# A change to a kernel

A Trainium2 kernel in raw Bass. Each change is traced through the code before it is run; then its result is given, and at the end why.

## The inputs

From the reference program:

~~~python
D_MODEL = 1024
BATCH = 1
SEQ = 128
DEPTH = 1
DEC_BATCH = 1
DEC_SEQ = 512
PAST_LEN = 256
GRID_W = 64
D_MIX = D_MODEL
D_LRU = D_MIX // 2
LRU_BLOCKS = 8
LRU_BW = D_LRU // LRU_BLOCKS
LRU_C = 8.0
CONV_W = 4
CONV_LEFT = 2
D_HGRN = D_MIX - D_LRU
HG_HEADS = 4
HG_DK = D_HGRN // HG_HEADS
HG_DV = D_HGRN // HG_HEADS
CHUNK = 16
N_EXPERTS = 16
EC_CAPACITY_FACTOR = 2
D_EXPERT = D_MODEL
N_MOD = 6
IN_SIZES = (D_LRU, D_LRU, D_HGRN, D_HGRN, D_HGRN, D_HGRN, D_HGRN)
D_IN = sum(IN_SIZES)
EPS = 1e-6
kernel_name = "hybrid_rglru_hgrn2_ec_moe_diffusion_step"
_drawn_inputs = setup_inputs
def setup_inputs(seed: int = 0) -> dict:
    key = jax.random.key(seed)
    ks = jax.random.split(key, 32)
    f32 = jnp.float32
    nrm = lambda k, shape, s: jax.random.normal(k, shape, f32) * s
    u = jax.random.uniform(ks[14], (DEPTH, 2, D_LRU), f32, minval=0.9, maxval=0.999)
    a0 = u ** (1.0 / LRU_C)
    return {
        "x_prompt": nrm(ks[0], (BATCH, SEQ, D_MODEL), 1.0),
        "x_sample": nrm(ks[1], (DEC_BATCH, DEC_SEQ, D_MODEL), 1.0),
        "state_lru": nrm(ks[2], (DEC_BATCH, DEPTH, 2, D_LRU), 0.5),
        "state_hgrn": nrm(ks[3], (DEC_BATCH, DEPTH, 2, HG_HEADS, HG_DK, HG_DV), 0.5),
        "c": nrm(ks[4], (DEC_BATCH, D_MODEL), 1.0),
        "c_ctx": nrm(ks[5], (D_MODEL,), 1.0),
        "w_ada": nrm(ks[6], (DEPTH, D_MODEL, N_MOD * D_MODEL), 0.5 * D_MODEL ** -0.5),
        "b_ada": nrm(ks[7], (DEPTH, N_MOD * D_MODEL), 0.01),
        "norm_mix": 1.0 + nrm(ks[8], (DEPTH, D_MODEL), 0.02),
        "w_in": nrm(ks[9], (DEPTH, D_MODEL, D_IN), D_MODEL ** -0.5),
        "conv_w": nrm(ks[10], (DEPTH, CONV_W, D_LRU), CONV_W ** -0.5),
        "conv_b": nrm(ks[11], (DEPTH, D_LRU), 0.01),
        "lru_wa": nrm(ks[12], (DEPTH, 2, LRU_BLOCKS, LRU_BW, LRU_BW), LRU_BW ** -0.5),
        "lru_ba": nrm(ks[13], (DEPTH, 2, D_LRU), 0.01),
        "lru_wx": nrm(ks[15], (DEPTH, 2, LRU_BLOCKS, LRU_BW, LRU_BW), LRU_BW ** -0.5),
        "lru_bx": nrm(ks[16], (DEPTH, 2, D_LRU), 0.01),
        "lru_lambda": jnp.log(a0) - jnp.log1p(-a0),
        "norm_lru": 1.0 + nrm(ks[17], (DEPTH, D_LRU), 0.02),
        "hgrn_gamma": nrm(ks[18], (2, DEPTH + 1, D_HGRN), 0.5),
        "norm_hgrn": 1.0 + nrm(ks[19], (DEPTH, HG_DV), 0.02),
        "w_out": nrm(ks[20], (DEPTH, D_MIX, D_MODEL), D_MIX ** -0.5),
        "norm_ffn": 1.0 + nrm(ks[21], (DEPTH, D_MODEL), 0.02),
        "w_router": nrm(ks[22], (DEPTH, D_MODEL, N_EXPERTS), D_MODEL ** -0.5),
        "w_gate": nrm(ks[23], (DEPTH, N_EXPERTS, D_MODEL, D_EXPERT), D_MODEL ** -0.5),
        "w_up": nrm(ks[24], (DEPTH, N_EXPERTS, D_MODEL, D_EXPERT), D_MODEL ** -0.5),
        "w_down": nrm(ks[25], (DEPTH, N_EXPERTS, D_EXPERT, D_MODEL), D_EXPERT ** -0.5),
        "norm_final": 1.0 + nrm(ks[26], (D_MODEL,), 0.02),
    }
def setup_inputs(seed=0):
    import zlib
    import numpy as np
    out = dict(_drawn_inputs(seed))
    spreads = {}
    factors = {'state_lru': 4.627,
     'state_hgrn': 8.0,
     'norm_mix': 3.513,
     'lru_ba': 8.0,
     'lru_bx': 8.0,
     'norm_lru': 8.0,
     'norm_hgrn': 8.0,
     'norm_ffn': 7.726,
     'norm_final': 2.785}
    for name, (base, spread) in spreads.items():
        noise = np.random.default_rng([zlib.crc32(name.encode()), seed]).standard_normal(out[name].shape)
        drawn = base * np.exp(spread * noise) if base else spread * noise
        out[name] = __import__('jax').numpy.asarray(drawn.astype(out[name].dtype))
    for name, factor in factors.items():
        out[name] = (out[name] * factor).astype(out[name].dtype)
    return out
~~~

## The kernel

This version passes the check below. Parts that the changes do not touch are left out, as marked.

~~~python
import numpy as np
import concourse.bass as bass
from concourse import mybir
from contextlib import ExitStack
F32 = mybir.dt.float32
I32 = mybir.dt.int32
U32 = mybir.dt.uint32
ALU = mybir.AluOpType
ACT = mybir.ActivationFunctionType
AX = mybir.AxisListType
P = 128
D = 1024
KT = D // P
TS, TP = 512, 128
T = TS + TP
NT = T // P
# ... lines 17 to 22 left out
NE = 16
CS, CP = 2 * TS // NE, 2 * TP // NE
CE = CS + CP
PAIRS = NE // 2
# ... lines 27 to 64 left out
FILL = []
# ... lines 66 to 75 left out
def program(nc, x_prompt, x_sample, state_lru, state_hgrn, c, c_ctx, w_ada, b_ada, norm_mix, w_in,
# ... lines 77 to 79 left out
    h_rows = nc.dram_tensor("h_rows", [T, D], F32).ap()
# ... lines 81 to 83 left out
    with ctx:
# ... lines 85 to 87 left out
        def sem(name):
            return ctx.enter_context(nc.semaphore(name))
# ... lines 90 to 93 left out
        reg_c = sb("reg_c", [P, 6400])
        reg_d = sb("reg_d", [P, 5120])
        reg_e = sb("reg_e", [P, 2048])
        o_sum = sb("o_sum", [P, T])
        state_out = sb("state_out", [P, P])
        ident = sb("ident", [P, P])
        causal = sb("causal", [P, P], I32)
        ones = sb("ones", [P, P])
# ... lines 102 to 120 left out
        sp = sb("sp", [P, 6, 8])
# ... lines 122 to 127 left out
        stat = sb("stat", [P, 4, NT])
# ... lines 129 to 138 left out
        pa = [ps("pa0"), ps("pa1")]
        p45, p67 = ps("p45"), ps("p67")
        hT = reg_a[:, :].rearrange("p (k t) -> p k t", k=KT)
        acc = reg_a[:, :].rearrange("p (i d) -> p i d", i=NT)
# ... lines 143 to 156 left out
        wbd = reg_e[:, :].rearrange("p (g d j e) -> p g d j e", g=2, d=2, j=LT)
        cum = reg_c[:, 0:T]
        lf = reg_c[:, T:2 * T]
        kk = reg_c[:, 2 * T:3 * T]
        W = [reg_c[:, (3 + m) * T:(4 + m) * T] for m in range(7)]
        k_tok = lf[:, 0:512]
        raw = [[reg_d[:, s * 2560 + m * T:s * 2560 + (m + 1) * T] for m in range(4)] for s in range(2)]
        scT = reg_e[:, 0:T]
        causal3 = causal[:, :].unsqueeze(1).to_broadcast([P, 3, P])
        v_tok = reg_e[:, T:2 * T]
        s0 = [reg_e[:, 1280 + b * P:1280 + (b + 1) * P] for b in range(2)]
        s123 = [reg_e[:, 1536 + b * P:1536 + (b + 1) * P] for b in range(3)]
        g1r = [reg_c[:, (4 + g) * D:(5 + g) * D] for g in range(2)]
        g2r = reg_c[:, 4 * D:5 * D]
        y_tmp = reg_c[:, 2 * D:3 * D]
        dump = [o_sum[:, 0:512], reg_e[:, 1280:1792]]
        h_tok = [reg_c[:, (1 - b) * D:(2 - b) * D] for b in range(2)]
# ... lines 174 to 176 left out
        affT = reg_e[0:NE, 0:T]
        val_h = [reg_e[0:NE, 640 + 64 * b:704 + 64 * b] for b in range(2)]
        idx_h = [reg_e[0:NE, 768 + 64 * b:832 + 64 * b].bitcast(U32) for b in range(2)]
        idf_h = [reg_e[0:NE, 896 + 64 * b:960 + 64 * b] for b in range(2)]
        first = reg_e[0:NE, 1024:1088].bitcast(I32)
        gate_p = hn[:, 0:LT * P]
        val_s = reg_e[0:NE, 1088:1152]
        val_p = reg_e[0:NE, 1152:1168]
        idx_p = reg_e[0:NE, 1168:1184].bitcast(U32)
        idf_p = reg_e[0:NE, 1184:1232]
        slots_in_s, slots_in_p = pa[1][:, 0:512], pa[1][:, 512:1024]
        count_row = reg_e[:, 512:512 + T]
        g2q = o_sum[:, 0:512]
        which = reg_d[:, 2 * D:2 * D + T]
        out_q = reg_d[:, 2 * D + T:2 * D + T + 512]
        row_f = sp[:, 0:2, 0]
# ... lines 193 to 198 stand in the diff
            return p67[:, P:P + NE] if i < NT - 1 else pa[1][:, 896:896 + NE]
        def affT_in(i):
            return p67[0:NE, 512:512 + P] if i < NT - 1 else pa[1][0:NE, 768:768 + P]
        def fours(x):
            h = x.shape[1] // 512
            if h == 1:
                return x.rearrange("p (q k) -> p k q", k=4)
            return x.rearrange("p (h q k) -> p h k q", h=h, k=4)
        def in_fours(x):
            h = x.shape[1] // 512
            if h == 1:
                return x.rearrange("p (k q) -> p k q", k=4)
            return x.rearrange("p (h k q) -> p h k q", h=h, k=4)
        xsT = reg_b[:, 0:KT * P].rearrange("p (k n) -> p k n", k=KT)
# ... lines 213 to 218 left out
        spare = {("g", 0, 0): [reg_d[:, 0:D], reg_d[:, D:2 * D], reg_d[:, 4 * D:5 * D], reg_c[:, 3 * D:4 * D]],
                 ("u", 1, 1): [reg_a[:, k4 * D:(k4 + 1) * D] for k4 in range(4)],
                 ("d", 0, 0): [hT_p[:, :, :].rearrange("p k t -> p (k t)"), reg_d[:, 3 * D:4 * D], reg_c[:, 2 * D:3 * D],
                               reg_a[:, 4 * D:5 * D]],
                 ("d", 0, 1): [reg_c[:, 5 * D:6 * D], reg_d[:, 2 * D:3 * D], reg_e[:, 0:D], reg_e[:, D:2 * D]]}
        x_raw = reg_d[:, 0:KT * (P + 32)].rearrange("p (k n) -> p k n", k=KT)
        xg_s = reg_c[:, 0:D]
        xg_p = reg_c[0:32, D:2 * D]
        out_s = reg_c[:, 2 * D:3 * D]
        out_p = reg_c[:, 3 * D:4 * D]
        four = [pa[0], pa[1], p45, p67]
# ... lines 230 to 249 left out
        s_zero, zeroed = sem("gate_weights_zeroed"), sem("zeroed_by_vector")
# ... lines 251 to 259 left out
        act_step, dve_step, pool_step = sem("act_step"), sem("dve_step"), sem("pool_step")
# ... lines 261 to 281 left out
        st_dma = sem("state_stored")
        hsq, hn_ps, hlog, hstd, hy = sem("head_squares"), sem("head_norm_sums"), sem("head_norm_log"), sem("head_norm_rstd"), sem("head_y_done")
        lst_ps, lst_done = sem("lru_state_turned"), sem("lru_state_row")
        s_xre, rows_in_s, g2_in = sem("x_reloaded"), sem("rows_loaded"), sem("g2_rows_loaded")
# ... lines 286 to 292 stand in the diff
        wrs_done, rb_ps, rb_done = sem("router_scaled"), sem("router_bias_sums"), sem("router_bias")
        topk_s, topk_p = sem("sample_topk_done"), sem("prompt_topk_done")
        slots_ps, rows_s_done, rows_p_done = sem("slots_ps"), sem("sample_slots_done"), sem("prompt_slots_done")
        nf_in = sem("norm_final_loaded")
        acc_store = [sem("sample_residual_stored"), sem("prompt_residual_stored")]
        g_s, g_p = sem("sample_rows_gathered"), sem("prompt_rows_gathered")
        xs_ps, xs_done, xp_ps, xp_done = sem("xs_turned"), sem("xs_ready"), sem("xp_turned"), sem("xp_ready")
# ... lines 300 to 347 left out
        def _(sp_eng):
            for i in range(NT):
                src = x_sample[0, i * P:(i + 1) * P, :] if i < NT - 1 else x_prompt[0]
                sp_eng.dma_start(x_tok[:, i, :], src).then_inc(s_x[i], 16)
            def mixed(c):
                s = SLOT_OF[("ada", c)][0]
                for g in range(2):
                    sp_eng.dma_start(ring[:, s, :, 2 * P * g:2 * P * g + 2 * P], w_mix_v[:, :, g, c, :]).then_inc(loaded[s], 16)
            def first_columns(a, b, done):
                s = SLOT_OF[("in", IN_XR)][0]
                sp_eng.dma_start(ring[:, s, a:b, :], w_in_v[:, a:b, IN_XR * 512:(IN_XR + 1) * 512]).then_inc(done, 16)
# ... lines 359 to 364 left out
            for what, s in LOADS[1 + MIXED:]:
                kind, i = what
                turn = SLOT_OF[what][1]
                if turn:
                    sp_eng.wait_ge(freed[s], turn)
                src = {"ada": w_ada_v, "in": w_in_v, "out": w_out_v}[kind][:, :, i * 512:(i + 1) * 512]
                sp_eng.dma_start(ring[:, s], src).then_inc(loaded[s], 16)
# ... lines 372 to 375 left out
            def head_load(m, kh, e):
                s, turn = chunk(m, kh, e, True)
                sp_eng.wait_ge(freed[s], turn)
                sp_eng.dma_start(wide[:, s], expert_rows(0, m, kh, e)).then_inc(loaded[s], 16)
            def spare_row(what, k4, done):
                sp_eng.dma_start(spare[what][k4].unsqueeze(1), expert_rows(0, *what)[:, k4:k4 + 1, :]).then_inc(done, 16)
# ... lines 382 to 384 left out
            sp_eng.wait_ge(hy, HEADS)
# ... lines 386 to 388 left out
            sp_eng.wait_ge(ht_ps, NT - 1)
            sp_eng.wait_ge(pool_step, NT + 2)
            sp_eng.wait_ge(ss2, NT - 1)
            sp_eng.wait_ge(acc_store[0], 16 * (NT - 1))
            for k4 in range(4):
                spare_row(("u", 1, 1), k4, loaded[SLOTS])
# ... lines 395 to 401 stand in the diff
            for k4 in range(4):
                sp_eng.dma_start(wide[:, s, k4:k4 + 1], expert_rows(0, *QUARTERS)[:, k4:k4 + 1, :]).then_inc(loaded[s], 16)
            sp_eng.wait_ge(spare_rows, 16 * 4)
            sp_eng.wait_ge(y_ps, 2 * NT)
            sp_eng.wait_ge(lg_ps, NT - 1)
            for k4 in range(2):
                spare_row(("d", 0, 0), k4, spare_rows)
# ... lines 409 to 415 stand in the diff
            spare_row(("d", 0, 0), 3, spare_rows)
            sp_eng.wait_ge(lg_ps, NT)
            spare_row(("d", 0, 1), 1, spare_rows)
            sp_eng.wait_ge(slots_ps, 2)
            for k4 in range(2, 4):
                spare_row(("d", 0, 1), k4, spare_rows)
            for e in range(2):
                head_load("d", 1, e)
            with sp_eng.Fori(1, PAIRS) as i:
                for m, kh, e in PAIR_LOADS:
                    s, turn = chunk(m, kh, e)
                    sp_eng.wait_ge(freed[s], i * 2 + turn)
                    sp_eng.dma_start(wide[:, s], expert_rows(i, m, kh, e)).then_inc(loaded[s], 16)
            sp_eng.dma_start(nf_row, norm_final.partition_broadcast(P)).then_inc(nf_in, 16)
            for e in range(2):
                for kind in range(2):
                    sp_eng.wait_ge(added[e][kind], 16 * (PAIRS - 1))
            for i in range(NT):
                sp_eng.dma_start(acc[:, i, :], sum_rows[i * P:(i + 1) * P, :]).then_inc(back, 16)
            for i in range(NT):
                sp_eng.wait_ge(f_y, i + 1)
                dst = y_sample[0, i * P:(i + 1) * P, :] if i < NT - 1 else y_prompt[0]
                sp_eng.dma_start(dst, acc[:, i, :]).then_inc(y_dma, 16)
            sp_eng.wait_ge(y_dma, NT * 16)
        @block.gpsimd
        def _(pool):
            nc.gpsimd.memset(eps[:, :], EPS).then_inc(s_consts, 1)
            nc.gpsimd.memset(ident[:, :], 0.0).then_inc(pool_step, 1)
            nc.gpsimd.memset(ones[:, :], 1.0).then_inc(s_consts, 1)
            pool.wait_ge(pool_step, 1)
            nc.gpsimd.affine_select(out=ident[:, :], in_=ident[:, :], compare_op=ALU.not_equal, fill=1.0, base=0,
                                    pattern=[[-1, P]], channel_multiplier=1).then_inc(s_consts, 1)
            nc.gpsimd.memset(causal[:, :], 1).then_inc(pool_step, 1)
            pool.wait_ge(pool_step, 2)
            nc.gpsimd.affine_select(out=causal[:, :], in_=causal[:, :], compare_op=ALU.is_ge, fill=0.0, base=0,
                                    pattern=[[1, P]], channel_multiplier=-1).then_inc(s_consts, 1)
            nc.gpsimd.memset(reg_e[:, :], 0.0).then_inc(s_zero, 1)
            pool.wait_ge(s_zero, 1)
# ... lines 454 to 469 left out
            nc.gpsimd.tensor_copy(hT_p[:, :, :], hT[:, :, TS:T]).then_inc(pool_step, 1)
# ... lines 471 to 479 left out
                    pool.dma_start(new_state_hgrn[0, 0, (u - 1) % 2, (u - 1) // 2], state_out[:, :]).then_inc(st_dma, 16)
                if u == UNITS - 1:
                    pool.wait_ge(rows_cp, 1)
                    pool.dma_start(mod_rows.rearrange("r (k q) -> (r k) q", q=P), row_turn[:, :]).then_inc(rows_st, 16)
# ... lines 484 to 489 stand in the diff
            for n in range(2):
                for g in range(2):
                    pool.dma_start(x_mod[:, n, g, :].rearrange("p (h k) -> p h k", h=2),
                                   mod_rows[4 + 2 * n + g].rearrange("(h p k) -> p h k", h=2, k=4)).then_inc(rows_in_s, 16)
            def rows_out(i):
                pool.wait_ge(h_ready, i + 1)
                if i >= 2:
                    pool.wait_ge(h_store[i % 2], 16 * (i // 2))
                nc.gpsimd.tensor_tensor(in_fours(h_tok[i % 2]), fours(acc[:, i, :]),
                                        stat[:, 3, i:i + 1].unsqueeze(2).unsqueeze(3).to_broadcast([P, 2, 4, P]), ALU.mult).then_inc(pool_step, 1)
                pool.wait_ge(pool_step, 4 + i)
                pool.dma_start(h_rows[i * P:(i + 1) * P, :], h_tok[i % 2]).then_inc(h_store[i % 2], 16)
            for i in range(NT - 1):
                rows_out(i)
            pool.wait_ge(empty[0], N_USE // 2 + 1)
            pool.wait_ge(gr_y, LT)
            nc.gpsimd.tensor_tensor(yT[:, 0:LT, TS:T], yT[:, 0:LT, TS:T], gate_p.rearrange("p (j t) -> p j t", j=LT),
                                    ALU.mult).then_inc(gr_y, 1)
            def gather_s(i):
                pool.indirect_dma_start(xg_s, None, h_rows[0:TS, :], bass.IndirectOffsetOnAxis(row_s[:, i:i + 1], 0)).then_inc(g_s, 16)
            def gather_p(i):
                pool.indirect_dma_start(xg_p, None, h_rows, bass.IndirectOffsetOnAxis(row_p[:, i:i + 1], 0)).then_inc(g_p, 16)
            pool.wait_ge(rows_s_done, 1)
# ... lines 513 to 531 stand in the diff
                    pool.wait_ge(xr_done, i + 1)
                    gather_s(i + 2)
                    gather_p(i + 2)
                if i == 0:
# ... lines 536 to 540 left out
                pool.indirect_dma_start(sum_rows, bass.IndirectOffsetOnAxis(row_s[0:CS, i:i + 1], 0), out_s[0:CS, :], None,
                                        compute_op=ALU.add).then_inc(added[0][0], 16)
                pool.wait_ge(added[0][0], 16 * (i + 1))
                pool.indirect_dma_start(sum_rows, bass.IndirectOffsetOnAxis(row_b[:, i:i + 1], 0), out_s[CS:2 * CS, :], None,
                                        compute_op=ALU.add).then_inc(added[1][0], 16)
                pool.wait_ge(out_done, 3 * i + 6)
                pool.indirect_dma_start(sum_rows, bass.IndirectOffsetOnAxis(row_p[0:CP, i:i + 1], 0), out_p[0:CP, :], None,
                                        compute_op=ALU.add).then_inc(added[0][1], 16)
                pool.wait_ge(added[0][1], 16 * (i + 1))
                pool.indirect_dma_start(sum_rows, bass.IndirectOffsetOnAxis(row_b[0:CP, 8 + i:9 + i], 0), out_p[32:32 + CP, :], None,
                                        compute_op=ALU.add).then_inc(added[1][1], 16)
                pool.wait_ge(added[1][0], 16 * (i + 1))
# ... lines 553 to 559 stand in the diff
            def mm(out, lhsT, rhs, start=True, stop=True, **kw):
                return nc.tensor.matmul(out, lhsT, rhs, start=start, stop=stop, **kw)
            def wait_load(what):
                s, turn = SLOT_OF[what]
# ... lines 564 to 570 left out
            def project_sample(item, ks=range(KT)):
# ... lines 572 to 575 left out
                for k in ks:
                    r = mm(pa[n % 2][:, 0:TS], ring[:, s, k, j * P:(j + 1) * P], hT[:, k, 0:TS], k == 0, k == KT - 1)
                if g == IN_GR and ks[-1] == KT - 1:
                    r.then_inc(full, 1)
            def project_prompt(item):
# ... lines 581 to 584 left out
                for k in range(KT):
                    r = mm(pa[n % 2][:, TS:T], ring[:, s, k, j * P:(j + 1) * P], hT[:, k, TS:T], k == 0, k == KT - 1)
# ... lines 587 to 605 left out
            def ada_turn(at):
                pe.wait_ge(adr_done, ada_round(at))
                if at < MIXED:
                    nc.tensor.transpose(ada_at(at, 1), ada_sb[:, (at % 2) * P:(at % 2 + 1) * P], ident[:, :]).then_inc(ada_ps, 1)
# ... lines 610 to 662 left out
            def lru_sum():
# ... lines 664 to 666 left out
                mm(p45[:, TS:T], ones[:, :], sq[0][:, TS:T]).then_inc(ln_ps, 1)
                nc.tensor.transpose(p67[0:8, 0:P], lru_last[:, :, :].rearrange("p d j -> p (d j)"), ident[:, :]).then_inc(lst_ps, 1)
            def head_norm(h):
# ... lines 670 to 672 left out
                mm(p45[:, TS:T], ones[:, :], hn[:, TS:T]).then_inc(hn_ps, 1)
# ... lines 674 to 740 left out
            def gate_prompt(a, b):
                s = SLOT_OF[("in", IN_GR)][0]
                if a == 0:
                    pe.wait_ge(pool_step, 3)
                    pe.wait_ge(y_free, 6)
# ... lines 746 to 762 left out
            def y_sums(i, a, b):
                m = N_USE + i
                for n in range(a, b):
                    half, at = n // KT, n % KT
                    s = SLOT_OF[("out", half)][0]
                    if at == 0:
# ... lines 769 to 771 left out
                        else:
                            pe.wait_ge(y_free, 2 * (i - 2) + half + 1)
# ... lines 774 to 785 left out
            nc.tensor.transpose(p67[:, P:P + N_MODT], prow[0:N_MODT, P:2 * P], ident[0:N_MODT, 0:N_MODT]).then_inc(pe_cols, 1)
# ... lines 787 to 799 left out
            nc.tensor.transpose(p67[:, N_ONCE:N_PARAM], lrow[0:nl, :], ident[0:nl, 0:nl]).then_inc(pe_late, 1)
# ... lines 801 to 845 left out
            for u in range(UNITS):
                fill = FILL[u]
# ... lines 848 to 858 left out
                if u == 6:
                    pe.wait_ge(mods_done, 5)
                    pe.wait_ge(hlog, u // 2)
                    nc.tensor.transpose(p45[0:64, 896:1024], row_cols[:, :, :, :].rearrange("p n g k -> p (n g k)"),
                                        ident[:, :]).then_inc(rows_ps, 1)
# ... lines 864 to 912 left out
            def logits_add(i):
                pe.wait_ge(rb_done, 3 + i)
                mm(logits_in(i), part[i % 2], stack[:, :]).then_inc(lg_ps, 1)
            def aff_turn(i):
# ... lines 917 to 919 left out
                nc.tensor.transpose(affT_in(i), aff[:, i % 2, :], ident[:, :]).then_inc(at_ps, 1)
# ... lines 921 to 960 left out
            mm(p45[:, 0:512], ident[:, :], reg_b[:, 0:512])
            pe.wait_ge(topk_s, 1)
            pe.wait_ge(y_free, 2 * (NT - 1))
            for m, src in enumerate((idf_h[1], val_s)):
                for odd in range(2):
                    mm(slots_in_s[64 * odd:64 * odd + 64, 8 * m:8 * m + 8], src, ident[0:NE, odd:NE:2])
            mm(slots_in_s[0:CS, 16:24], idf_h[1], ident[0:NE, 1:NE:2]).then_inc(slots_ps, 1)
# ... lines 968 to 973 stand in the diff
                for q in range(4):
                    r = mm(slots_in_p[32 * q:32 * q + CP, 16:24], val_p, ident[0:NE, q % 2:NE:2])
                r.then_inc(slots_ps, 1)
            def turn_rows():
                pe.wait_ge(g_s, 16)
# ... lines 979 to 987 stand in the diff
                if i == NT - 1:
                    pe.wait_ge(fin_add, 2)
                for half in range(2):
                    cols = slice(512 * half, 512 * half + 512)
                    pe.wait_ge(out_done, 3 * PAIRS + (1 + half if i < 3 else 3))
                    if i < NT - 1:
                        r = mm(dst[:, cols], which[:, i * P:(i + 1) * P], out_s[:, cols])
                    else:
                        rows = slice(64 * half, 64 * half + 64)
                        r = mm(dst[:, cols], which[rows, TS:T], out_q[rows, :])
                    r.then_inc(oh_ps, 1)
            def pair(i, head, last=False):
# ... lines 1000 to 1010 left out
                def sample_sums(m, kh, half, xT, dst, steps=(0, 1, 2, 3)):
                    cols = slice(half * 512, half * 512 + 512)
                    for k4 in steps:
                        k = 4 * kh + k4
                        for q in range(P // SW):
                            rows = slice(q * SW, (q + 1) * SW)
                            w = weights(m, kh, q * SW // CS, k4, head)[:, cols]
                            r = mm(dst[rows, cols], xT[:, k, rows], w, k == 0, k == KT - 1)
                    return r
                def prompt_sums(m, kh, xT, dst, steps=(0, 1, 2, 3)):
                    for k4 in steps:
                        k = 4 * kh + k4
                        for q in range(4):
                            half, e = q // 2, q % 2
                            s, _ = chunk(m, kh, e, head)
                            w = weights(m, kh, e, k4, head)[:, half * 512:half * 512 + 512]
                            r = mm(dst[32 * q:32 * q + CP, :], xT(k, e), w, k == 0, k == KT - 1)
                            if k4 == 3 and half == 1:
                                r.then_inc(freed[s], 1)
                    return r
                def rows_p(k, e):
                    return xpT[:, k, e, :]
                def hidden_p(k, e):
                    at = 64 * (k // 4) + 32 * e
                    return hpT[:, k % 4, at:at + CP]
# ... lines 1036 to 1064 stand in the diff
                    use("g", 0)
                    sample_sums("g", 0, 0, xsT, pa[0])
                    sample_sums("g", 0, 1, xsT, pa[0])
                    prompt_sums("g", 0, rows_p, p45[:, 0:512])
                    use("g", 1)
                    sample_sums("g", 1, 0, xsT, pa[0]).then_inc(g_ps, 1)
                    sample_sums("g", 1, 1, xsT, pa[0]).then_inc(g_ps, 1)
                    prompt_sums("g", 1, rows_p, p45[:, 0:512])
                    pe.wait_ge(out_done, i * 3 + 3)
                    use("u", 0)
                    sample_sums("u", 0, 0, xsT, pa[1])
                    sample_sums("u", 0, 1, xsT, pa[1])
                prompt_sums("u", 0, rows_p, p45[:, 512:1024])
                use("u", 1)
                sample_sums("u", 1, 0, xsT, pa[1]).then_inc(u_ps2, 1)
                sample_sums("u", 1, 1, xsT, pa[1]).then_inc(u_ps2, 1)
                prompt_sums("u", 1, rows_p, p45[:, 512:1024])
                use("d", 0)
                pe.wait_ge(ht2_done, i * 4 + 1)
                sample_sums("d", 0, 0, hsT, p67)
                sample_sums("d", 0, 1, hsT, p67)
                if not last:
                    pe.wait_ge(ht2_done, i * 4 + 2)
                    prompt_sums("d", 0, hidden_p, p45[:, 512:1024])
                    use("d", 1)
                    pe.wait_ge(ht2_done, i * 4 + 3)
                    sample_sums("d", 1, 0, hsT, p67).then_inc(d_ps, 1)
                    sample_sums("d", 1, 1, hsT, p67).then_inc(d_ps, 1)
                    pe.wait_ge(ht2_done, i * 4 + 4)
                    prompt_sums("d", 1, hidden_p, p45[:, 512:1024])
                else:
                    pe.wait_ge(ht2_done, i * 4 + 2)
                    prompt_sums("d", 0, hidden_p, p45[:, 512:1024])
                    use("d", 1)
                    pe.wait_ge(ht2_done, i * 4 + 3)
                    sample_sums("d", 1, 0, hsT, p67).then_inc(d_ps, 1)
                    sample_sums("d", 1, 1, hsT, p67).then_inc(d_ps, 1)
# ... lines 1102 to 1114 left out
            pe.wait_ge(y_free, 2 * NT)
# ... lines 1116 to 1120 left out
        def _(act):
            steps = [0]
            def chain(ins):
                steps[0] += 1
                ins.then_inc(act_step, 1)
                act.wait_ge(act_step, steps[0])
            def A(out, in_, f, **kw):
                return nc.scalar.activation(out, in_, f, **kw)
# ... lines 1129 to 1134 left out
            A(stat[:, 2, 0:1], eps[:, 0:1], ACT.Sqrt).then_inc(rstd_x, 1)
            for i in range(NT):
                act.wait_ge(s_x[i], 16)
                A(yT_rows[:, i, :], x_tok[:, i, :], ACT.Square, accum_out=stat[:, 0, i:i + 1]).then_inc(ss_x, 1)
# ... lines 1139 to 1141 left out
                A(stat[:, 2, i:i + 1], stat[:, 0, i:i + 1], ACT.Sqrt, bias=eps[:, 0:1], scale=1.0 / D).then_inc(rstd_x, 1)
# ... lines 1143 to 1145 left out
            def ada_copy(at):
                if at < MIXED:
# ... lines 1148 to 1151 left out
                    A(ada_sb[:, (at % 2) * P:(at % 2 + 1) * P], ada_at(at, 0), ACT.Copy).then_inc(adr_done, 1)
# ... lines 1153 to 1157 left out
                A(ada_sb[:, :], p45[:, P:3 * P], ACT.Copy).then_inc(adr_done, 1)
            def x_copy(i, turned):
                act.wait_ge(xt_ps, turned)
                A(hT[:, 4:KT, i * P:(i + 1) * P], x_at(i, 1).rearrange("p (k t) -> p k t", k=4), ACT.Copy).then_inc(xt_act, 1)
# ... lines 1162 to 1169 left out
            A(sp[:, 1, :], sp[:, 0, :], ACT.Exp, scale=-1.0).then_inc(sp_e, 1)
            A(lb[:, :], dgam[:, :], ACT.Sigmoid).then_inc(sp_e, 1)
            A(oml[:, :], dgam[:, :], ACT.Sigmoid, scale=-1.0).then_inc(sp_e, 1)
            ada_copy(2)
            ada_copy(3)
            def conv_input(j):
# ... lines 1176 to 1183 left out
                A(xpad[j % 2][:, ns + CONV_LEFT:ns + CONV_LEFT + TP], four[j][:, TS:T], ACT.Copy).then_inc(xr_in, 1)
# ... lines 1185 to 1195 left out
            def lru_tanh(j):
# ... lines 1197 to 1199 left out
                for d in range(2):
                    act.wait_ge(gate_in, 4 * j + 2 * d + 1)
                    A(th[b][d], rg[b][d], ACT.Tanh, scale=sp[:, 3, 4 * d + j:4 * d + j + 1]).then_inc(gates_done, 1)
            def lru_exp(j):
                b = j % 2
                act.wait_ge(gates_done, 2 * j + 2)
                for d in range(2):
                    A(rg[b][d], rg[b][d], ACT.Exp, scale=sp[:, 4, 4 * d + j:4 * d + j + 1]).then_inc(a_done, 1)
# ... lines 1208 to 1215 left out
            def projected(item):
# ... lines 1217 to 1222 left out
                elif g == IN_GR:
                    A(raw[0][h][:, 0:TS], src[:, 0:TS], ACT.Gelu_apprx_tanh).then_inc(e, 1)
                else:
                    m = {IN_Q: 2, IN_FF: 0, IN_FB: 1, IN_V: 3}[g]
                    A(raw[h % 2][m], src, ACT.Silu if g == IN_Q else ACT.Copy).then_inc(e, 1)
# ... lines 1228 to 1258 left out
            A(a2[0], p45[:, 0:T], ACT.Ln, bias=eps[:, 0:1], scale=1.0 / (LT * P)).then_inc(ln_log, 1)
            act.wait_ge(ln_log, 1)
            A(a2[0], a2[0], ACT.Exp, scale=-0.5).then_inc(ln_rstd, 1)
# ... lines 1262 to 1264 left out
            def head_log(h):
                act.wait_ge(hn_ps, h + 1)
                A(hn[:, :], p45[:, 0:T], ACT.Ln, bias=eps[:, 0:1], scale=1.0 / DK).then_inc(hlog, 1)
            def head_rstd(h):
                act.wait_ge(hlog, h + 1)
                A(hn[:, :], hn[:, :], ACT.Exp, scale=-0.5).then_inc(hstd, 1)
            def v_copy(u):
                act.wait_ge(vt_ps, u + 1)
                A(v_tok, p67[:, 0:T], ACT.Copy).then_inc(vt_done, 1)
            for u in range(UNITS):
                h, d = u // 2, u % 2
                rw, fill = raw[h % 2], FILL[u]
# ... lines 1277 to 1292 left out
                A(lf, W[6], ACT.Ln, bias=lb[:, 4 * d + h:4 * d + h + 1], scale=oml[:, 4 * d + h:4 * d + h + 1]).then_inc(lfk, 1)
# ... lines 1294 to 1307 left out
                A(W[6], W[6], ACT.Exp, scale=-1.0).then_inc(exp_done, 1)
# ... lines 1309 to 1323 left out
                if d == 0 or u == UNITS - 1:
                    projected(fill[0])
                for item in fill[1:-1]:
                    projected(item)
                act.wait_ge(kt_ps, u + 1)
                A(k_tok, p67[:, 0:512], ACT.Copy).then_inc(kt_done, 1)
                if u in ADA_UNIT:
                    ada_copy(ADA_UNIT[u])
                projected(fill[-1])
            act.wait_ge(pool_step, 3)
            act.dma_start(acc[:, 0:NT - 1, :], x_sample[0].rearrange("(i p) d -> p i d", p=P)).then_inc(s_xre, 16)
            act.dma_start(acc[:, NT - 1, :], x_prompt[0]).then_inc(s_xre, 16)
# ... lines 1336 to 1338 left out
            def rows_in():
                act.wait_ge(xs_ps, 1)
                for k in range(KT // 2, KT):
                    r = A(xsT[:, k, :], p67[:, k * P:(k + 1) * P], ACT.Identity, bias=x_mod[:, 1, 0, k:k + 1],
                          scale=x_mod[:, 0, 0, k:k + 1])
                r.then_inc(xs_done, 1)
            for i in range(NT):
                for half in range(2):
                    if half == 1:
                        A(sp[:, 4, 0:1], eps[:, 0:1], ACT.Sqrt)
# ... lines 1349 to 1351 left out
                    r = A(dump[half], acc[:, i, half * 512:half * 512 + 512], ACT.Square, accum_out=ss_h[:, half, i:i + 1])
                r.then_inc(ss2, 1)
                act.dma_start(sum_rows[i * P:(i + 1) * P, :], acc[:, i, :]).then_inc(acc_store[int(i == NT - 1)], 16)
                if i == NT - 2:
                    act.wait_ge(ht_ps, i + 1)
                    act.wait_ge(lg_ps, i - 1)
# ... lines 1358 to 1367 stand in the diff
                    if i >= 2:
                        act.wait_ge(lg_ps, i - 1)
                    A(accT[i % 2], p45[:, :], ACT.Copy).then_inc(ht_done, 1)
                act.wait_ge(mx_done, i + 1)
                A(aff[:, i % 2, :], z_rt[:, i % 2, :], ACT.Exp, bias=sm[:, i % 2, 0:1],
                  accum_out=sm[:, i % 2, 1:2]).then_inc(ex_done, 1)
                if i == NT - 2:
                    act.wait_ge(full, N_USE + 1)
                    A(gate_p, pa[0][:, 0:LT * P], ACT.Gelu_apprx_tanh).then_inc(empty[0], 1)
            def hidden(i, head=False):
                for half in range(2):
                    act.wait_ge(g_ps, i * 2 + half + 1)
                    cols_ = slice(half * 512, half * 512 + 512)
                    A(in_fours(hid_s[:, cols_]), fours(pa[0][:, cols_]), ACT.Silu).then_inc(silu_done, 1)
                act.wait_ge(*uses(i, "g", 1, 1, head))
                A(in_fours(hid_p), fours(p45[:, 0:512]), ACT.Silu).then_inc(silu_done, 1)
            def next_rows(i, head=False):
                act.wait_ge(*uses(i - 1, "u", 1, 1, head))
                act.wait_ge(xr_done, i)
                for k in range(KT):
                    r = A(xsT[:, k, :], x_raw[:, k, 0:P], ACT.Identity, bias=x_mod[:, 1, 0, k:k + 1], scale=x_mod[:, 0, 0, k:k + 1])
                r.then_inc(xs_done, 2)
                for k in range(KT):
                    r = A(xpT[:, k, :, :].rearrange("p e n -> p (e n)"), x_raw[:, k, P:P + 32], ACT.Identity,
                          bias=x_mod[:, 1, 1, k:k + 1], scale=x_mod[:, 0, 1, k:k + 1])
                r.then_inc(xp_done, 1)
            hidden(0, True)
            next_rows(1, True)
            with act.Fori(1, PAIRS - 1) as i:
                hidden(i)
                next_rows(i + 1)
            hidden(PAIRS - 1)
            chain(A(stat[:, 2, 0:1], eps[:, 0:1], ACT.Sqrt))
            for i in range(NT):
# ... lines 1402 to 1404 left out
                A(sq_out[i % 2], acc[:, i, :], ACT.Square, accum_out=stat[:, 0, i:i + 1]).then_inc(f_ss, 1)
                act.wait_ge(f_ss, i + 1)
                A(stat[:, 2, i:i + 1], stat[:, 0, i:i + 1], ACT.Sqrt, bias=eps[:, 0:1], scale=1.0 / D).then_inc(f_std, 1)
        @block.vector
        def _(dve):
            steps = [0]
            def chain(ins):
                steps[0] += 1
                ins.then_inc(dve_step, 1)
                dve.wait_ge(dve_step, steps[0])
# ... lines 1415 to 1421 left out
            def x_rows(i):
                dve.wait_ge(rstd_x, i + 2)
                chain(V.reciprocal(stat[:, 3, i:i + 1], stat[:, 2, i:i + 1]))
                V.tensor_scalar(x_tok[:, i, :], x_tok[:, i, :], stat[:, 3, i:i + 1], None, ALU.mult).then_inc(x_norm, 1)
# ... lines 1426 to 1438 left out
            def ada_bias(at):
# ... lines 1440 to 1447 left out
                for n in range(2):
                    c = at + n
                    V.tensor_tensor(mods[:, 4 * c:4 * c + 4, :], ada_at(at + n, 1).rearrange("p (m x) -> p m x", x=32)[:, :, 0:2],
                                    bv[:, 4 * c:4 * c + 4].unsqueeze(2).to_broadcast([P, 4, 2]), ALU.add).then_inc(ada_add, 1)
# ... lines 1452 to 1497 left out
            V.tensor_scalar(sp[:, 3, :], acc8, 8.0, None, ALU.mult).then_inc(sp_done, 1)
# ... lines 1499 to 1537 left out
            def lru_in(j):
# ... lines 1539 to 1548 left out
                for d in range(2):
                    r = V.scalar_tensor_tensor(th[b][d], a2[d], 1.0, th[b][d], ALU.add, ALU.mult).then_inc(z_done, 1)
                dve.wait_ge(z_done, 2 * j + 2)
            def lru_scan(j):
# ... lines 1553 to 1563 left out
                V.tensor_tensor(xc[j], th[b][0], th[b][1], ALU.add).then_inc(lru_done, 1)
# ... lines 1565 to 1599 left out
            def gate_sample(j):
                m = USE[(IN_GR, j)]
                dve.wait_ge(empty[m % 2], m // 2 + 1)
                V.tensor_tensor(yT[:, j, 0:TS], yT[:, j, 0:TS], raw[0][j][:, 0:TS], ALU.mult).then_inc(gr_y, 1)
            for u in range(UNITS):
# ... lines 1605 to 1636 left out
                if u == 6:
                    dve.wait_ge(rows_ps, 1)
                    dve.wait_ge(rb_ps, 1)
                    V.tensor_copy(row_turn[:, :], p45[0:64, 896:1024]).then_inc(rows_cp, 1)
                    V.tensor_copy(bias_col[:, :], p45[0:NE, 768:770]).then_inc(rb_done, 1)
                if u == 7:
                    dve.wait_ge(rb_ps, 2)
                    V.tensor_copy(rt_bias[:, :, :].rearrange("p g e -> p (g e)"), p45[:, 768:768 + 2 * NE]).then_inc(rb_done, 1)
# ... lines 1645 to 1687 left out
                else:
                    dve.wait_ge(o_done, u)
                    V.tensor_tensor(o_sum[:, 0:TS], o_sum[:, 0:TS], p67[:, 0:TS][:, ::-1], ALU.add)
                    V.tensor_tensor(o_sum[:, TS:T], o_sum[:, TS:T], p67[:, TS:T][:, ::-1], ALU.add).then_inc(o_done, 1)
# ... lines 1692 to 1694 left out
            def residual(i, half):
# ... lines 1696 to 1700 left out
                V.tensor_tensor(y_tmp[:, cols_], pa[m % 2][:, cols_], g1r[g][:, cols_], ALU.mult).then_inc(y_free, 1)
                dve.wait_ge(y_free, 2 * i + half + 1)
                V.tensor_tensor(acc[:, i, cols_], acc[:, i, cols_], y_tmp[:, cols_], ALU.add).then_inc(acc_done, 1)
            def turned_rows(i):
# ... lines 1705 to 1707 left out
                V.tensor_copy(accT[i % 2][:, 0:n], p45[:, 0:n]).then_inc(ht_done, 1)
            def norm_sum(i):
                dve.wait_ge(ss2, i + 1)
                V.tensor_tensor(stat[:, 1, i:i + 1], ss_h[:, 0, i:i + 1], ss_h[:, 1, i:i + 1], ALU.add).then_inc(h_sc, 1)
            def norm_rstd(i):
                dve.wait_ge(h_std, i + 1)
                V.reciprocal(stat[:, 3, i:i + 1], stat[:, 2, i:i + 1]).then_inc(h_ready, 1)
            def parts(i):
# ... lines 1716 to 1718 left out
                V.tensor_copy(part[i % 2], part_in(i)).then_inc(rb_done, 1)
            def softmax(i):
                g = int(i == NT - 1)
                dve.wait_ge(lg_ps, i + 1)
                dve.wait_ge(h_ready, i + 1)
                chain(V.scalar_tensor_tensor(z_rt[:, i % 2, :], logits_in(i), stat[:, 3, i:i + 1], rt_bias[:, g, :], ALU.mult, ALU.add))
                chain(V.reduce_max(sm[:, i % 2, 2:3], z_rt[:, i % 2, :], AX.X))
# ... lines 1726 to 1740 left out
                    if n + 8 < val.shape[1]:
                        chain(V.match_replace(row, v8, row, -1.0))
            half_row = [affT[:, 256 * b:256 * b + 256] for b in range(2)]
            residual(0, 0)
# ... lines 1745 to 1750 stand in the diff
            norm_rstd(0)
            parts(0)
            residual(1, 0)
            softmax(0)
# ... lines 1755 to 1785 left out
            chain(V.tensor_scalar(idf_h[1], idf_h[1], float(TS // 2), None, ALU.add))
            chain(V.tensor_tensor(first, val_h[0], back_val, ALU.is_ge))
# ... lines 1788 to 1790 left out
            dve.wait_ge(slots_ps, 1)
            V.tensor_copy(row_s[:, 0:PAIRS], slots_in_s[:, 0:8]).then_inc(rows_s_done, 1)
            V.tensor_copy(row_b[:, 0:8], slots_in_s[0:CS, 16:24])
            V.tensor_copy(slot_s[:, :, :].rearrange("p a b -> p (a b)"), slots_in_s[:, 0:16])
            def rows_in():
                dve.wait_ge(xs_ps, 1)
                for k in range(KT // 2):
                    r = V.tensor_scalar(xsT[:, k, :], p67[:, k * P:(k + 1) * P], x_mod[:, 0, 0, k:k + 1], x_mod[:, 1, 0, k:k + 1],
                                        ALU.mult, ALU.add)
# ... lines 1800 to 1804 left out
            norm_sum(4)
            norm_rstd(4)
            parts(4)
            softmax(4)
# ... lines 1809 to 1816 stand in the diff
            dve.sem_inc(out_done, 3)
            def prompt_rows_in():
                dve.wait_ge(xp_ps, 1)
                for k in range(KT):
                    r = V.tensor_scalar(xpT[:, k, :, :].rearrange("p e n -> p (e n)"), p67[:, k * 32:(k + 1) * 32],
                                        x_mod[:, 0, 1, k:k + 1], x_mod[:, 1, 1, k:k + 1], ALU.mult, ALU.add)
                r.then_inc(xp_done, 1)
# ... lines 1824 to 1827 left out
                    r = V.transpose(dst[blk, :, to:to + 32], at[rows, :, blk])
                return r
            def next_rows(i):
                dve.wait_ge(xp_done, i)
# ... lines 1832 to 1838 stand in the diff
                    dve.wait_ge(silu_done, i * 3 + half + 1)
                    dve.wait_ge(u_ps2, i * 2 + half + 1)
                    V.tensor_tensor(in_fours(hid_half[half]), in_fours(hid_half[half]), fours(pa[1][:, half * 512:half * 512 + 512]),
                                    ALU.mult).then_inc(hid_done, 1)
# ... lines 1843 to 1856 left out
                V.tensor_tensor(in_fours(hid_p), in_fours(hid_p), fours(p45[:, 512:1024]), ALU.mult).then_inc(hid_done, 1)
# ... lines 1858 to 1900 left out
            dve.wait_ge(out_free, PAIRS)
# ... lines 1902 to 1907 left out
            def add_rows(i):
# ... lines 1909 to 1911 left out
                for half in range(2):
                    cols_ = slice(512 * half, 512 * half + 512)
                    dve.wait_ge(oh_ps, 2 * i + half + 1)
                    V.tensor_tensor(acc[:, i, cols_], acc[:, i, cols_], src[:, cols_], ALU.add).then_inc(fin_add, 1)
# ... lines 1916 to 1920 left out
            def prompt_out():
                dve.wait_ge(*uses(last, "d", 1, 1, False))
                V.tensor_tensor(out_q, p45[:, 512:1024], g2q, ALU.mult).then_inc(out_done, 1)
# ... lines 1924 to 1955 left out
~~~

## The check

Each version is built for the chip and then run in the instruction-level simulator with its race detector on. The run must end, and the outputs must be finite and agree with the reference within bounds. A version can fail by a data race, a semaphore race, a deadlock, NaN or inf, wrong values, a read of memory that it has not written, or a refusal by the build. The simulator fills memory that was never written with NaN and refuses most reads of bytes that still belong to an earlier tile.

## Change 1, to the kernel above

~~~diff
--- before.py
+++ after.py
@@ -193,6 +193,9 @@
         def copies(i):
             return i + 1 + (i >= NT - 2)
         part = [ada_sb[:, b * P:(b + 1) * P] for b in range(2)]
+        tri, tok_col = reg_c[:, 6144:6144 + P], sp[:, 5, 0:2]
+        idx_01 = reg_e[0:NE, 1232:1264]
+        marks = part[1][:, 0:32]
         def part_in(i):
             return p67[:, 0:P] if i < NT - 1 else pa[1][:, 640:640 + P]
         def logits_in(i):
@@ -286,7 +289,7 @@
         y_ps, y_free = sem("y_sums"), sem("y_taken")
         acc_done, ss2, h_sc, h_std = sem("residual_done"), sem("ffn_squares"), sem("ffn_var"), sem("ffn_std")
         h_ready = sem("ffn_rstd")
-        h_last = sem("prompt_rows_normed")
+        marks_done = sem("prompt_marks_done")
         h_store = [sem("h_stored0"), sem("h_stored1")]
         ht_ps, ht_done, lg_ps, mx_done, ex_done, aff_done, at_ps, at_done = (sem(x) for x in (
             "h_turned", "hT_ready", "logits_ps", "max_done", "exp_done", "aff_done", "aff_turned", "affT_ready"))
@@ -395,7 +398,7 @@
             s, turn = chunk(*HALVES, True)
             sp_eng.wait_ge(freed[s], turn)
             sp_eng.dma_start(wide[:, s, 0:2], expert_rows(0, *HALVES)[:, 0:2, :]).then_inc(loaded[s], 16)
-            sp_eng.wait_ge(y_free, 2 * NT - 1)
+            sp_eng.wait_ge(g_s, 16)
             sp_eng.dma_start(wide[:, s, 2:4], expert_rows(0, *HALVES)[:, 2:4, :]).then_inc(loaded[s], 16)
             s, turn = chunk(*QUARTERS, True)
             sp_eng.wait_ge(freed[s], turn)
@@ -409,7 +412,7 @@
             sp_eng.wait_ge(acc_done, 2 * NT)
             spare_row(("d", 0, 0), 2, spare_rows)
             spare_row(("d", 0, 1), 0, spare_rows)
-            sp_eng.wait_ge(h_last, 1)
+            sp_eng.wait_ge(pool_step, NT + 3)
             sp_eng.wait_ge(ss2, NT)
             sp_eng.wait_ge(acc_store[1], 16)
             sp_eng.wait_ge(ht_ps, NT)
@@ -484,6 +487,10 @@
             pool.wait_ge(s_done, 2 * HEADS)
             pool.dma_start(new_state_hgrn[0, 0, 1, HEADS - 1], state_out[:, :]).then_inc(st_dma, 16)
             pool.wait_ge(o_ps, UNITS)
+            nc.gpsimd.memset(tri, 1.0).then_inc(s_zero, 1)
+            pool.wait_ge(s_zero, 2)
+            nc.gpsimd.affine_select(out=tri, in_=tri, compare_op=ALU.is_ge, fill=0.0, base=0,
+                                    pattern=[[1, P]], channel_multiplier=-1).then_inc(s_zero, 1)
             pool.wait_ge(rows_st, 16)
             for g in range(2):
                 pool.dma_start(g1r[g], mod_rows[g].partition_broadcast(P)).then_inc(rows_in_s, 16)
@@ -513,19 +520,16 @@
             pool.wait_ge(h_store[0], 16 * 2)
             pool.wait_ge(h_store[1], 16 * 2)
             gather_s(0)
-            pool.wait_ge(h_last, 1)
-            pool.dma_start(h_rows[TS:T, :], h_tok[0]).then_inc(h_store[0], 16)
-            pool.wait_ge(rows_p_done, 1)
-            pool.wait_ge(h_store[0], 16 * 3)
-            gather_p(0)
+            rows_out(NT - 1)
             pool.wait_ge(y_ps, 2 * NT)
-            pool.wait_ge(g_p, 16)
             pool.sem_inc(out_free, 1)
             pool.wait_ge(acc_store[0], 16 * (NT - 1))
             pool.wait_ge(acc_store[1], 16)
             pool.wait_ge(xs_ps, 1)
             gather_s(1)
             pool.wait_ge(xp_ps, 1)
+            pool.wait_ge(rows_p_done, 1)
+            pool.wait_ge(h_store[0], 16 * 3)
             gather_p(1)
             for i in range(PAIRS - 1):
                 if i < PAIRS - 2:
@@ -553,7 +557,7 @@
                 pool.wait_ge(added[1][1], 16 * (i + 1))
                 pool.sem_inc(out_free, 1)
             pool.wait_ge(g_s, 16 * PAIRS)
-            pool.wait_ge(g_p, 16 * PAIRS)
+            pool.wait_ge(g_p, 16 * (PAIRS - 1))
             pool.wait_ge(st_dma, 16 * (1 + 2 * HEADS))
         @block.tensor
         def _(pe):
@@ -968,6 +972,7 @@
             y_last(1, (0, 1, 2, 3))
             def prompt_slots():
                 pe.wait_ge(topk_p, 1)
+                mm(slots_in_p[:, 32:64], ones[0:NE, :], idx_01)
                 mm(slots_in_p[0:32, 0:8], idf_p[:, 16:48], ident[0:NE, 0:NE:2], True, False)
                 mm(slots_in_p[0:32, 0:8], idf_p[:, 0:32], ident[0:NE, 1:NE:2], False, True)
                 mm(slots_in_p[0:CP, 8:16], idf_p[:, 16:32], ident[0:NE, 1:NE:2])
@@ -979,9 +984,11 @@
                 for k in range(KT):
                     r = nc.tensor.transpose(p67[:, k * P:(k + 1) * P], xg_s[:, k * P:(k + 1) * P], ident[:, :])
                 r.then_inc(xs_ps, 1)
-            def turn_prompt_rows():
+            def pick_prompt_rows():
+                pe.wait_ge(pool_step, NT + 3)
+                pe.wait_ge(marks_done, 1)
                 for k in range(KT):
-                    r = nc.tensor.transpose(p67[:, k * 32:(k + 1) * 32], xg_p[:, k * P:(k + 1) * P], ident[0:32, 0:32])
+                    r = mm(p67[:, k * 32:(k + 1) * 32], h_tok[(NT - 1) % 2][:, k * P:(k + 1) * P], marks)
                 r.then_inc(xp_ps, 1)
             def add_rows(i):
                 dst = (pa[0], pa[1], p67, p45, pa[0])[i]
@@ -1036,29 +1043,27 @@
                 if head:
                     use("g", 0)
                     pe.wait_ge(xs_done, 2)
-                    sample_sums("g", 0, 0, xsT, pa[0], (0, 1))
+                    sample_sums("g", 0, 0, xsT, pa[0], (0,))
                     logits(NT - 1)
-                    sample_sums("g", 0, 0, xsT, pa[0], (2,))
+                    sample_sums("g", 0, 0, xsT, pa[0], (1,))
                     logits_add(NT - 1)
-                    sample_sums("g", 0, 0, xsT, pa[0], (3,))
+                    sample_sums("g", 0, 0, xsT, pa[0], (2, 3))
                     sample_sums("g", 0, 1, xsT, pa[0], (0,))
                     aff_turn(NT - 1)
                     sample_sums("g", 0, 1, xsT, pa[0], (1, 2, 3))
+                    prompt_slots()
                     use("g", 1)
                     sample_sums("g", 1, 0, xsT, pa[0], (0,))
-                    prompt_slots()
+                    pick_prompt_rows()
                     sample_sums("g", 1, 0, xsT, pa[0], (1, 2, 3)).then_inc(g_ps, 1)
+                    pe.wait_ge(xp_done, 1)
+                    prompt_sums("g", 0, rows_p, p45[:, 0:512])
                     sample_sums("g", 1, 1, xsT, pa[0]).then_inc(g_ps, 1)
+                    prompt_sums("g", 1, rows_p, p45[:, 0:512])
                     pe.wait_ge(out_done, 3)
                     use("u", 0)
                     sample_sums("u", 0, 0, xsT, pa[1])
-                    pe.wait_ge(g_p, 16)
-                    turn_prompt_rows()
-                    sample_sums("u", 0, 1, xsT, pa[1], (0, 1))
-                    pe.wait_ge(xp_done, 1)
-                    prompt_sums("g", 0, rows_p, p45[:, 0:512])
-                    prompt_sums("g", 1, rows_p, p45[:, 0:512])
-                    sample_sums("u", 0, 1, xsT, pa[1], (2, 3))
+                    sample_sums("u", 0, 1, xsT, pa[1])
                 else:
                     pe.wait_ge(xs_done, i * 2 + 2)
                     pe.wait_ge(xp_done, i + 1)
@@ -1358,10 +1363,6 @@
                     A(accT[i % 2][:, 512:D], p45[:, 512:D], ACT.Copy).then_inc(ht_done, 1)
                 act.wait_ge(h_sc, i + 1)
                 A(stat[:, 2, i:i + 1], stat[:, 1, i:i + 1], ACT.Sqrt, bias=eps[:, 0:1], scale=1.0 / D).then_inc(h_std, 1)
-                if i == NT - 1:
-                    act.wait_ge(h_ready, NT)
-                    act.wait_ge(h_store[0], 16 * 2)
-                    A(in_fours(h_tok[0]), fours(acc[:, i, :]), ACT.Copy, scale=stat[:, 3, i:i + 1]).then_inc(h_last, 1)
                 A(sp[:, 4, 1:2], eps[:, 0:1], ACT.Exp)
                 if i < NT - 2:
                     act.wait_ge(ht_ps, i + 1)
@@ -1745,6 +1746,9 @@
             residual(0, 1)
             for g in range(2):
                 V.memset((idf_p[:, 0:16], idf_p[:, 32:48])[g], 0.0)
+            dve.wait_ge(s_zero, 3)
+            chain(V.reduce_sum(tok_col[:, 0:1], tri, AX.X))
+            V.tensor_scalar(tok_col[:, 1:2], tok_col[:, 0:1], -1.0, float(T), ALU.mult, ALU.add)
             V.memset(row_s[:, :], 0)
             V.memset(row_p[:, :], 0).then_inc(zeroed, 1)
             norm_sum(0)
@@ -1809,8 +1813,12 @@
             turned(4)
             best(affT[:, TS:T], val_p, idx_p, 0, CP)
             chain(V.tensor_copy(idf_p[:, 16:32], idx_p))
-            V.tensor_scalar(idf_p[:, 16:32], idf_p[:, 16:32], float(TS), None, ALU.add).then_inc(topk_p, 1)
+            chain(V.tensor_scalar(idf_p[:, 16:32], idf_p[:, 16:32], float(TS), None, ALU.add))
+            for e in range(2):
+                r = V.tensor_scalar(idx_01[:, CP * e:CP * e + CP], idf_p[:, 16:32], ident[0:NE, e:e + 1], None, ALU.mult)
+            r.then_inc(topk_p, 1)
             dve.wait_ge(slots_ps, 2)
+            V.tensor_scalar(marks, slots_in_p[:, 32:64], tok_col[:, 1:2], None, ALU.is_equal).then_inc(marks_done, 1)
             V.tensor_copy(row_p[:, 0:PAIRS], slots_in_p[0:32, 0:8]).then_inc(rows_p_done, 1)
             V.tensor_copy(row_b[0:CP, 8:16], slots_in_p[0:CP, 8:16])
             chain(V.tensor_copy(slot_q[:, :], slots_in_p[:, 16:24]))
@@ -1832,7 +1840,7 @@
                 dve.wait_ge(g_s, i * 16 + 16)
                 for q in range(4):
                     turn_group(x_raw, xg_s, q, 32 * q)
-                dve.wait_ge(g_p, i * 16 + 16)
+                dve.wait_ge(g_p, i * 16)
                 turn_group(x_raw, xg_p, 0, P).then_inc(xr_done, 1)
             def hidden(i, head=False):
                 def weighed(half):
~~~

### Trace

1. Hunks in order.
- New views: `tri` = reg_c 6144:6272, `tok_col` = sp row 5 columns 0:2, `idx_01` = reg_e[0:16, 1232:1264], `marks` = ada_sb columns 128:160.
- Semaphore `h_last` goes; `marks_done` comes.
- SP: the second half of HALVES waits `g_s` 16, not `y_free` 9; the `h_last` wait becomes `pool_step` 8.
- Pool: builds `tri` with `s_zero` 2 and 3; `rows_out(4)` replaces the ACT-made rows; `gather_p(0)` goes; the last `g_p` wait is 112.
- PE: one matmul into pa[1] 544:576, `pick_prompt_rows` into p67 0:256, and a new order in the head pair.
- ACT: the `h_last` block goes.
- DVE: `tok_col`, `idx_01` and `marks` are computed; the `g_p` wait is i*16.

2. `tri` lies inside W[6] (5760:6400). Could a scan unit still use W[6]? Pool has waited `s_done` 8 and `o_ps` UNITS. The load of g1r[1] (5120:6144) overwrites another part of W[6] behind those waits; its extra `rows_st` wait concerns a store prepared at unit 6. Thus the final unit's protection is the same two waits. The later spare ("d",0,1) in reg_c ends at 6144, where `tri` begins, and g1r and g2r also end there or below.

3. The `tri` chain: memset brings `s_zero` to 2, Pool waits 2, and affine_select brings it to 3. This also meets the Trainium skill's warning (GPSIMD Engine Reference) that consecutive Pool instructions are no barrier between cores. DVE waits 3 before `reduce_sum`. The condition is t-p >= 0, so partition p sums 128-p. The chained value gives 640-(128-p) = 512+p: 512 at p=0, 576 at p=64, 639 at p=127. These are the h_rows indices of the prompt tokens. The printed early wait on `s_zero` is 1, reached before these increments.

4. `idx_01`: `idf_p[:,16:32]` holds index+512, and its producer is now chained before the two reads. Column e of ident keeps only expert e: columns 0:16 carry expert 0, 16:32 carry expert 1, zero in other rows. Both passes write all 32 columns over 16 partitions. The second carries `topk_p`; VectorE is a FIFO, so the first is complete too. PE waits `topk_p`. The SP overwrite of reg_e by ("d",0,1), k4=2 and 3, waits `slots_ps` 2, whose increment is on a later PE matmul. No overlap remains.

5. The ones matmul has K=16, M=128, N=32, and broadcasts each index to 128 partitions. Does its start flag harm another group in the upper bank of pa[1]? The logits group and the affinity transpose were consumed before `topk_p`. The pair for columns 0:8 begins later and finishes without another start between. By the PSUM page of the Trainium skill, clearing bits leaves data, so columns 32:64 survive the later groups. The bank is next written by PE for "u" only after `out_done` 3, which DVE adds after the slot reads and the chained slot_q copy.

6. `marks` shares part[1]. Its last user is tile 3 in `logits_add(3)`; tile 4 uses part[0]. PE reached `slots_ps` 2 after both, and DVE writes `marks` behind that wait. The comparison takes one PSUM tensor, an SBUF [P,1] scalar and an SBUF output. `tok_col` was produced long before, with chained DVE completions between. PE waits `marks_done` before reading.

7. Selection: out = h_tok.T @ marks, [128 features, 32 slots] for each k. Slot n of expert e takes the token whose 512+p equals its index. The old transpose of gathered rows had slots 0:16 for expert 0 and 16:32 for expert 1: the same order. All 128 rows of h_tok are finite and written. The eight outputs fill p67 0:256. p67's older contents, the sample transposes, are drained by `xs_done` 2 before "g" begins.

8. `rows_out(4)`: it waits `h_ready` 5 and `h_store[0]` 32 (tiles 0 and 2 stored). Pool steps are 3, then 4 to 7 for tiles 0 to 3, then 8. Its own wait is 4+4=8, equal to NT+3 used by PE and SP. Thus h_tok[0], reg_c 1024:2048, is complete before the matmul and the store. The view layouts are those of the removed ACT copy. Both operands are in SBUF, legal for Pool. SP overwrites acc[:,4,:] only behind `pool_step` 8, `ss2` 5, `acc_store[1]` and `ht_ps` 5, covering its four readers.

9. xg_p is h_tok[0] partitions 0:32. Can `gather_p(1)` spoil it early? Pool waits `xp_ps` 1 after the last pick matmul, and `h_store[0]` 48 after the source store. `rows_p_done` also precedes the indirect read. h_rows is therefore landed. `gather_s(0)` touches only rows 0:512 while the last store writes 512:640.

10. Gather counts: calls now run 1 to 7. DVE `next_rows(1)` wants `g_p` 16, a middle i=4 wants 64, and i=7 wants 112; final Pool wait is 16*7=112. Each later gather follows `xr_done`, so two cannot fill one wait. `g_s` still runs 0 to 7, and the new SP threshold 16 is met before `gather_s(1)`, because that waits `xs_ps`, behind PE's own `g_s` 16.

11. Is a cycle formed through SP? HALVES' second part waits on `gather_s(0)`, which needs sample top-k, `slots_ps` 1 and stores of tiles 0 to 3. The out weights for those are loaded earlier in LOADS. Slot reuse is guarded by `freed[s]` before the first half; the dropped `y_free` was an additional threshold. Later `y_ps` 10 and `acc_done` 10 waits remain.

12. PE head order: prompt slots need only the aff turn; pick needs Pool step 8 and `marks`; DVE then drains p67, and PE waits `xp_done` 1 before using xpT. p45 0:512 is free after logits(4) consumed the accT copies. `g_ps` 1 is posted before the new wait; `g_ps` 2 now comes after it. DVE must do `prompt_rows_in` before pair 0's hidden multiply, which needs `u_ps2`, both before and after. Its call line is left out, but the printed waits show no cycle. ACT's prompt Silu still waits the "g" release.

13. Removing `wait g_p 16` before `out_free` leaves output buffers at reg_c 2D:4D, apart from xg_p. Removing ACT's waits leaves only a warm-up Exp and work with its own waits. Both close here.

14. No fault follows from the printed lines. The riskiest new access is PE's direct read of h_tok[0] against Pool's write and the later gather; `pool_step` NT+3 on one side and `xp_ps` 1 with `h_store[0]` 48 on the other close it. Residual risk lies in hidden aliases of sp row 5 and the reg_c tail. The forecast is a pass.

Verdict before the run: it passes the check (chance of passing: 85 in 100).

### Result

The version passed the check. It also gave the right result on a Trainium2 chip.

## Why change 1 passed

A near version failed with a data race:

~~~text
PsumBankConflict: PSUM bank conflict (core 0): DVE READ(pa1) and the earlier PE WRITE(pa1) both use PSUM bank 3, partitions 0-31, and nothing orders them: the earlier instruction is PE instruction #1690 and engine DVE is only synchronized with PE instructions through #1686.
Prior Instruction I-2624 :  PE Matmult out=[dt.float32@pa1_set+528:[[1024, 16], [1, 8]]] in=[dt.float32@ident_set:[[128, 16], [2, 8]], dt.float32@reg_e_set+1152:[[2048, 16], [1, 16]]] start_tensor_calc=True stop_tensor_calc=True tile_size=(32, 32) tile_position=(0, 0) 
[cut]
~~~

From that version to this one:

~~~diff
--- before.py
+++ after.py
@@ -420,5 +420,5 @@
             sp_eng.wait_ge(lg_ps, NT)
             spare_row(("d", 0, 1), 1, spare_rows)
-            sp_eng.wait_ge(slots_ps, 3)
+            sp_eng.wait_ge(slots_ps, 2)
             for k4 in range(2, 4):
                 spare_row(("d", 0, 1), k4, spare_rows)
@@ -973,5 +973,5 @@
             def prompt_slots():
                 pe.wait_ge(topk_p, 1)
-                mm(slots_in_p[:, 32:64], ones[0:NE, :], idx_01).then_inc(slots_ps, 1)
+                mm(slots_in_p[:, 32:64], ones[0:NE, :], idx_01)
                 mm(slots_in_p[0:32, 0:8], idf_p[:, 16:48], ident[0:NE, 0:NE:2], True, False)
                 mm(slots_in_p[0:32, 0:8], idf_p[:, 0:32], ident[0:NE, 1:NE:2], False, True)
@@ -1820,5 +1820,4 @@
             dve.wait_ge(slots_ps, 2)
             V.tensor_scalar(marks, slots_in_p[:, 32:64], tok_col[:, 1:2], None, ALU.is_equal).then_inc(marks_done, 1)
-            dve.wait_ge(slots_ps, 3)
             V.tensor_copy(row_p[:, 0:PAIRS], slots_in_p[0:32, 0:8]).then_inc(rows_p_done, 1)
             V.tensor_copy(row_b[0:CP, 8:16], slots_in_p[0:CP, 8:16])
~~~

The place most easily broken is the DVE read of `slots_in_p[:, 32:64]` that makes `marks`. That view lies at pa[1] 544:576, in the same 2 KiB bank as the other prompt slots. PE writes this bank seven more times after the new `mm(slots_in_p[:, 32:64], ones[0:NE, :], idx_01)`: twice into 0:8, once into 8:16 and four times into 16:24.

Here only the last of the four carries `r.then_inc(slots_ps, 1)`. `dve.wait_ge(slots_ps, 2)` therefore stands behind all of those writes. PE next writes pa[1] for "u", after `pe.wait_ge(out_done, 3)`, which DVE raises after its slot reads.

The near version put an increment on the marks matmul, so value 2 arrived with seven writes still to come. Its message has DVE synchronized through PE #1686. The unordered write, #1690 at pa1+528, is the first 16:24 matmul. Counting back four places #1686 at the marks matmul. The DVE instruction is cut from the message; it is likely the `is_equal`, the only pa[1] read between waits 2 and 3.

The columns are disjoint, which does not help. The deciding rule is in the message and in the Trainium skill's PSUM page: engines must be ordered by bank and 32-partition quadrant, not by address.

The trace in hindsight. The forecast was right. Steps 4 to 6 hold the deciding facts: the `slots_ps` increment "is on a later PE matmul", the bank's next PE use waits `out_done` 3, and `marks` is written behind `slots_ps` 2. Step 5 asked about start flags and surviving data, however, and never asked whether DVE reads the bank while PE still writes other columns of it. Step 14 named the h_tok[0] handover as riskiest, while the near version broke at the slots bank.

Steps 11 and 12 rested on left-out lines: the slot mapping in `LOADS` and the call of `prompt_rows_in`. The run settles those doubts in the simulator, along with the hidden aliases feared in step 14, and the chip run gave the right result.

To carry over. When a new matmul shares a PSUM bank with a group that one final increment announces, check that the reader's wait stands behind the last PE write to that bank and quadrant, not only behind the write of the columns it reads.
